# A change to a kernel

A Trainium2 kernel in Tile. Each change is traced through the code before it is run; then its result is given, and at the end why.

## The inputs

From the reference program:

~~~python
D_MODEL = 1024
BATCH = 1
SEQ = 512
DEPTH = 1
PLE_DIM = 256
EPS = 1e-6
NEG_INF = -1e30
N_Q_HEADS = 8
N_KV_HEADS = 2
HEAD_DIM = 64
Q_PER_KV = N_Q_HEADS // N_KV_HEADS
WINDOW = 128
BLOCK = 128
LRU_WIDTH = D_MODEL
LRU_BLOCKS = 8
LRU_BLOCK_DIM = LRU_WIDTH // LRU_BLOCKS
CONV_WIDTH = 4
LRU_C = 8.0
PEER_HEADS = 8
PEER_KEYS = 128
PEER_N_EXPERTS = PEER_KEYS * PEER_KEYS
PEER_QDIM = 256
PEER_HALF = PEER_QDIM // 2
PEER_TOPK = 16
PEER_CHUNK = 128
Q_W = N_Q_HEADS * HEAD_DIM
KV_W = N_KV_HEADS * HEAD_DIM
SPLIT_POINTS = (Q_W, Q_W + KV_W, Q_W + 2 * KV_W, Q_W + 2 * KV_W + LRU_WIDTH,
                Q_W + 2 * KV_W + 2 * LRU_WIDTH, Q_W + 2 * KV_W + 2 * LRU_WIDTH + D_MODEL)
IN_WIDTH = Q_W + 2 * KV_W + 2 * LRU_WIDTH + 2 * D_MODEL
kernel_name = "hybrid_swa_rglru_peer_block"
_drawn_inputs = setup_inputs
def setup_inputs(seed: int = 0) -> dict:
    key = jax.random.key(seed)
    ks = jax.random.split(key, 32)
    L, D = DEPTH, D_MODEL
    nrm = lambda k, shape, s: jax.random.normal(k, shape, jnp.float32) * s
    a0 = jax.random.uniform(ks[10], (L, LRU_WIDTH), jnp.float32, 0.9, 0.999)
    return {
        "x": nrm(ks[0], (BATCH, SEQ, D), 1.0),
        "p": nrm(ks[1], (L, BATCH, SEQ, PLE_DIM), 1.0),
        "norm_mix_g": 1.0 + nrm(ks[2], (L, D), 0.02),
        "w_in": nrm(ks[3], (L, D, IN_WIDTH), D ** -0.5),
        "attn_sink": nrm(ks[4], (L, N_Q_HEADS), 0.5),
        "conv_w": nrm(ks[5], (L, CONV_WIDTH, LRU_WIDTH), CONV_WIDTH ** -0.5),
        "conv_b": nrm(ks[6], (L, LRU_WIDTH), 0.02),
        "lru_wa": nrm(ks[7], (L, LRU_BLOCKS, LRU_BLOCK_DIM, LRU_BLOCK_DIM), LRU_BLOCK_DIM ** -0.5),
        "lru_ba": nrm(ks[8], (L, LRU_WIDTH), 0.02),
        "lru_wx": nrm(ks[9], (L, LRU_BLOCKS, LRU_BLOCK_DIM, LRU_BLOCK_DIM), LRU_BLOCK_DIM ** -0.5),
        "lru_bx": nrm(ks[11], (L, LRU_WIDTH), 0.02),
        "lru_lambda": jnp.log(a0) - jnp.log1p(-a0),
        "w_up_attn": nrm(ks[12], (L, Q_W, D), Q_W ** -0.5),
        "w_up_lru": nrm(ks[13], (L, LRU_WIDTH, D), LRU_WIDTH ** -0.5),
        "w_o": nrm(ks[14], (L, D, D), D ** -0.5),
        "norm_ffn_g": 1.0 + nrm(ks[15], (L, D), 0.02),
        "peer_wq": nrm(ks[16], (L, D, PEER_HEADS * PEER_QDIM), D ** -0.5),
        "peer_k1": nrm(ks[17], (L, PEER_KEYS, PEER_HALF), PEER_HALF ** -0.5),
        "peer_k2": nrm(ks[18], (L, PEER_KEYS, PEER_HALF), PEER_HALF ** -0.5),
        "peer_u": nrm(ks[19], (L, PEER_N_EXPERTS, D), D ** -0.5),
        "peer_v": nrm(ks[20], (L, PEER_N_EXPERTS, D), PEER_HEADS ** -0.5),
        "norm_ple_g": 1.0 + nrm(ks[21], (L, D), 0.02),
        "ple_w_gate": nrm(ks[22], (L, D, D), D ** -0.5),
        "ple_w_proj": nrm(ks[23], (L, PLE_DIM, D), PLE_DIM ** -0.5),
        "final_g": 1.0 + nrm(ks[24], (D,), 0.02),
    }
def setup_inputs(seed=0):
    import zlib
    import numpy as np
    out = dict(_drawn_inputs(seed))
    spreads = {}
    factors = {'norm_mix_g': 3.489,
     'attn_sink': 29.846,
     'lru_ba': 8.0,
     'lru_bx': 8.0,
     'norm_ple_g': 64.0,
     'final_g': 8.143,
     'conv_b': 3.363,
     'norm_ffn_g': 8.0}
    for name, (base, spread) in spreads.items():
        noise = np.random.default_rng([zlib.crc32(name.encode()), seed]).standard_normal(out[name].shape)
        drawn = base * np.exp(spread * noise) if base else spread * noise
        out[name] = __import__('jax').numpy.asarray(drawn.astype(out[name].dtype))
    for name, factor in factors.items():
        out[name] = (out[name] * factor).astype(out[name].dtype)
    return out
~~~

## The kernel

This version passes the check below. Parts that the changes do not touch are left out, as marked.

~~~python
import math
from contextlib import ExitStack
import concourse.bass as bass
import concourse.tile as tile
from concourse import mybir
# ... lines 6 to 11 stand in the diff
OP = mybir.AluOpType
AX = mybir.AxisListType
S, D = 512, 1024
NT = S // 128
KD = D // 128
EPS = 1e-6
NEG = -1e30
# ... lines 19 to 28 stand in the diff
IB = 4
@with_exitstack
def trunk_kernel(ctx: ExitStack, tc: tile.TileContext, x, xT, pT, small, sinkb, rows, w_in, w_ua, w_ul,
                 w_ab, w_o, w_q, k12, uT, vP, uN, w_pg, w_pp, out):
    nc = tc.nc
    G = ctx.enter_context(tc.tile_pool(name="glob", bufs=1))
    wsx = ExitStack()
    WS = wsx.enter_context(tc.tile_pool(name="wstream", bufs=2))
    DR = ctx.enter_context(tc.tile_pool(name="dram", bufs=1, space=bass.MemoryType.DRAM))
    PSUM = bass.MemoryType.PSUM
    ps_pool = [None]
    def bank(tag, bufs):
        return ps_pool[0].tile([128, 512], F32, name="b" + tag, tag=tag, bufs=bufs)
    def split(pool, src, n, tag, lo_eng=None, bufs=2):
        hi = pool.tile([128, n], F32R, name=tag + "h", tag=tag + "h", bufs=bufs)
        lo = pool.tile([128, n], F32R, name=tag + "l", tag=tag + "l", bufs=bufs)
        nc.scalar.activation(hi, src, AF.Copy)
        (lo_eng or nc.gpsimd).tensor_tensor(lo, src, hi.bitcast(F32), OP.subtract)
        return hi, lo
    def wload(src, lo_eng=None):
        raw = WS.tile([128, 1024], F32, name="wr", tag="wr", bufs=NWR)
        nc.sync.dma_start(raw, src)
        return split(WS, raw, 1024, "w", lo_eng)
    def mm3(ps, lh, ll, rh, rl, first, last):
        nc.tensor.matmul(ps, lh, rh, start=first, stop=False)
        nc.tensor.matmul(ps, lh, rl, start=False, stop=False)
        nc.tensor.matmul(ps, ll, rh, start=False, stop=last)
    sm = G.tile([128, 72], F32, name="sm")
    nc.scalar.dma_start(sm, small)
# ... lines 58 to 65 left out
    nc.vector.tensor_scalar(ident, iota, part, None, op0=OP.is_equal)
    def row_of(j):
        return bass.AP(tensor=rows.tensor, offset=rows.offset + j * D, ap=[[0, 128], [1, D]])
    def rstd_of(pool, srcs, tag, junks, parts=False):
# ... lines 70 to 73 left out
        if parts:
# ... lines 75 to 77 left out
            nc.vector.tensor_tensor(ssq, sq[0], sq[1], OP.add)
# ... lines 79 to 81 left out
        nc.vector.tensor_scalar(ms, ssq, 1.0 / D, EPS, op0=OP.mult, op1=OP.add)
        nc.vector.tensor_scalar(y, ms.bitcast(I32), 1, None, op0=OP.logical_shift_right)
        nc.vector.tensor_scalar(y, y, -1.0, float(0x5F3759DF), op0=OP.mult, op1=OP.add)
        yf = y.bitcast(F32)
        for c in (-3.0, -12.0, -768.0):
# ... lines 87 to 91 left out
            nc.vector.scalar_tensor_tensor(yf, t, c, yf, op0=OP.add, op1=OP.mult)
        nc.vector.tensor_scalar(o, yf, -1.0 / 8192, None, op0=OP.mult)
        return o
    def norm_tile(pool, src, row, xn, hi, lo, tag, pst):
        r = rstd_of(pool, [src], tag, [xn])
        nc.vector.scalar_tensor_tensor(xn, src, r, row, op0=OP.mult, op1=OP.mult)
        transposed(xn, hi, lo, pst)
    def transposed(xn, hi, lo, pst):
        for q in range(2):
            ps = bank(*pst)
# ... lines 102 to 104 left out
            o = slice(4 * q, 4 * q + 4)
            nc.scalar.activation(hi[:, o], pv, AF.Copy)
            nc.vector.tensor_tensor(lo[:, o], pv, hi[:, o].bitcast(F32), OP.subtract)
    wdram = DR.tile([128, TD // GRP, 128 * GRP], F32, name="wdram")
    hdram = DR.tile([NT, 128, D], F32, name="hdram")
    ppdram = DR.tile([NT, 128, D], F32, name="ppdram")
    gdram = DR.tile([KD, 2, 128, S], F32, name="gdram")
    pre = ExitStack()
    X = pre.enter_context(tc.tile_pool(name="xn", bufs=1))
    xh = X.tile([128, KD, S], F32R, name="xh")
    xl = X.tile([128, KD, S], F32R, name="xl")
    ath = X.tile([128, 4, S], F32R, name="ath")
    atl = X.tile([128, 4, S], F32R, name="atl")
    rech = X.tile([128, KD, S], F32R, name="rech")
    recl = X.tile([128, KD, S], F32R, name="recl")
    psa = pre.enter_context(tc.tile_pool(name="psa", bufs=1, space=PSUM))
    ps_pool[0] = psa
    PJ, AT, RI = ("pj", 3), ("at", 3), ("ri", 2)
    F_AT = {0: 6, 1: 3, 2: 3, 3: 3, 4: 1}
    plan = [("kqv", c) for c in range(6)]
    fill = [(c, j) for c in range(KD) for j in range(2)]
    for r in range(NT + 1):
        x0, x1, o0, o1 = 2 * r, 2 * r + 1, 2 * r - 2, 2 * r - 1
        n = F_AT[r]
        here = [("fill",) + fill.pop(0) for _ in range(n)]
# ... lines 130 to 166 left out
    def proj(ps):
        wh, wl = w_next()
# ... lines 169 to 171 left out
    with tc.tile_pool(name="xin", bufs=1) as XI:
# ... lines 173 to 196 left out
    with tc.tile_pool(name="att", bufs=1) as A, tc.tile_pool(name="lru", bufs=1) as L:
# ... lines 198 to 219 left out
        first = [bank(*PJ), bank(*PJ)]
# ... lines 221 to 235 left out
        ps = bank(*PJ)
# ... lines 237 to 239 left out
        ps = bank(*AT)
        for t in range(NT):
            ts = slice(t * 128, (t + 1) * 128)
# ... lines 243 to 269 left out
        def a_exp(n, i):
            _, kw, _, _ = kspan(n)
# ... lines 272 to 281 left out
        def a_pt(n, i):
            jp, g = divmod(i, 2)
            kb0, _, _, _ = kspan(n)
# ... lines 285 to 294 left out
        def a_out(n):
            kb0, _, tq, _ = kspan(n)
            pth, ptl = pts.pop(n)
            for g in range(2):
                po = bank(*AT)
# ... lines 300 to 340 left out
        def l_split(n):
            wr = L.tile([128, 256], F32, name="abr", tag="abr", bufs=2)
            nc.sync.dma_start(wr, w_ab[n])
            cs[n] = split(L, wr, 256, "ab", nc.vector) + split(L, xc[n], S, "c", nc.vector)
        def l_gates(n):
            wh, wl, ch, cl = cs.pop(n)
# ... lines 347 to 366 left out
        def l_scan(n):
# ... lines 368 to 370 left out
            nc.vector.tensor_tensor_scan(th, a, i, 0.0, OP.mult, OP.add)
        def l_gproj(n):
            pgs_[n] = bank(*PJ)
            proj(pgs_[n])
        def l_gelu(n):
            a, i, th = gt.pop(n)
            nc.scalar.activation(a, pgs_.pop(n), AF.Gelu_apprx_tanh)
            nc.vector.tensor_tensor(th, th, a, OP.mult)
            hsc[n] = th
        def l_rec(n):
            hs = hsc.pop(n)
            nc.scalar.activation(rech[:, n, :], hs, AF.Copy)
            nc.vector.tensor_tensor(recl[:, n, :], hs, rech[:, n, :].bitcast(F32), OP.subtract)
        def f_proj(c, j):
            ps = bank(*PJ)
            proj(ps)
            g = L.tile([128, S], F32, name="gf", tag="gf", bufs=2)
            nc.scalar.activation(g, ps, AF.Copy)
            nc.scalar.dma_start(gdram[c, j], g)
        run = {"l_proj": l_proj, "l_gproj": l_gproj, "fill": f_proj, "a_score": a_score, "a_exp": a_exp, "a_pt": a_pt,
               "a_out": a_out, "l_conv": l_conv, "l_split": l_split, "l_exp": l_exp, "l_scan": l_scan,
               "l_gelu": l_gelu, "l_rec": l_rec, "l_gates": l_gates}
        with tc.manual_schedule(engines={mybir.EngineType.Activation, mybir.EngineType.PE}):
            for op in plan[6:]:
                run[op[0]](*op[1:])
    R = ExitStack()
    M = R.enter_context(tc.tile_pool(name="mrg", bufs=1, side="right"))
    mh = M.tile([128, KD, S], F32R, name="mh")
    ml = M.tile([128, KD, S], F32R, name="ml")
# ... lines 400 to 402 left out
    with tc.tile_pool(name="mrgt", bufs=1) as MT:
        for c in range(KD):
            gt_ = MT.tile([128, 2, S], F32, name="gt", tag="gt", bufs=2)
            nc.sync.dma_start(gt_, gdram[c].rearrange("j p s -> p j s"))
            nc.scalar.activation(gt_, gt_, AF.Sigmoid)
            gs = [gt_[:, 0], gt_[:, 1]]
            raw = MT.tile([128, 512], F32, name="uar", tag="uar", bufs=2)
            nc.sync.dma_start(raw, w_ua[c])
            wh, wl = split(MT, raw, 512, "ua", nc.vector, bufs=1)
            pa = bank(*RI)
            for k in range(4):
                w = slice(k * 128, (k + 1) * 128)
                mm3(pa, wh[:, w], wl[:, w], ath[:, k, :], atl[:, k, :], k == 0, k == 3)
            wh, wl = w_next()
            pl = bank(*AT)
            for k in range(KD):
                w = slice(k * 128, (k + 1) * 128)
                mm3(pl, wh[:, w], wl[:, w], rech[:, k, :], recl[:, k, :], k == 0, k == KD - 1)
            nc.vector.tensor_tensor(gs[0], pa, gs[0], OP.mult)
            nc.vector.tensor_tensor(gs[1], pl, gs[1], OP.mult)
            nc.vector.tensor_tensor(gs[0], gs[0], gs[1], OP.add)
            nc.scalar.activation(mh[:, c, :], gs[0], AF.Copy)
            nc.vector.tensor_tensor(ml[:, c, :], gs[0], mh[:, c, :].bitcast(F32), OP.subtract)
    for t in range(NT):
        nc.scalar.dma_start(h_t[t], x[t * 128:(t + 1) * 128, :])
    pre.close()
    ctx_u = ExitStack()
    psu = ctx_u.enter_context(tc.tile_pool(name="psu", bufs=1, space=PSUM))
    psb = ExitStack()
    ps_pool[0] = psb.enter_context(tc.tile_pool(name="psb", bufs=1, space=PSUM))
    GB, HB = ("g", 4), ("h", 2)
    pos = [bank(*GB) for _ in range(NT)]
    for kp in range(4):
        wh, wl = wload(w_o[0, kp], nc.vector if kp % 2 else None)
        for kk in range(2):
            k = 2 * kp + kk
            w = slice(kk * 512, (kk + 1) * 512)
            for t in range(NT):
                ts = slice(t * 128, (t + 1) * 128)
                mm3(pos[t], mh[:, k, ts], ml[:, k, ts], wh[:, w], wl[:, w], k == 0, k == KD - 1)
    for t in range(NT):
        o = h_t[t][:, 0:512]
        nc.vector.tensor_tensor(o, pos[t], o, OP.add)
    for kp in range(4):
        raw = WS.tile([128, 1024], F32, name="wr", tag="wr", bufs=NWR)
        nc.sync.dma_start(raw, w_o[1, kp])
        rv = raw.rearrange("p (k c) -> p k c", k=2)
        o = slice(2 * kp, 2 * kp + 2)
        nc.scalar.activation(woh[:, o], rv, AF.Copy)
        nc.vector.tensor_tensor(wol[:, o], rv, woh[:, o].bitcast(F32), OP.subtract)
    DN = ExitStack()
    Q = DN.enter_context(tc.tile_pool(name="xn2", bufs=1))
    x2h = Q.tile([128, KD, S], F32R, name="x2h")
    x2l = Q.tile([128, KD, S], F32R, name="x2l")
    x2t = Q.tile([128, D], F32, name="x2t")
    with tc.tile_pool(name="nrm2", bufs=1) as T:
        row = T.tile([128, D], F32, name="row")
        nc.sync.dma_start(row, row_of(1))
        pr = T.tile([128, 2 * S], F32, name="pr")
        nc.scalar.dma_start(pr, pT)
        ph, pl = split(T, pr, 2 * S, "p", nc.vector, bufs=1)
        wpr = T.tile([128, 2 * D], F32, name="wpr")
        nc.scalar.dma_start(wpr, w_pp)
        wph, wpl = split(T, wpr, 2 * D, "wp", nc.vector, bufs=1)
        for t in range(NT):
            ts = slice(t * 128, (t + 1) * 128)
            ps = bank(*GB)
            for k in range(KD):
                mm3(ps, mh[:, k, ts], ml[:, k, ts], woh[:, k, :], wol[:, k, :], k == 0, k == KD - 1)
            o = h_t[t][:, 512:]
            nc.vector.tensor_tensor(o, ps, o, OP.add)
            nc.sync.dma_start(hdram[t], h_t[t])
            xn = x2t if t < NTG else T.tile([128, D], F32, name="hn", tag="hn", bufs=2)
            norm_tile(T, h_t[t], row, xn, x2h[:, :, ts], x2l[:, :, ts], "b", HB)
        for t in range(NT):
            for q in range(2):
                pp = bank(*GB)
                for k in range(2):
                    a = slice(k * S + t * 128, k * S + t * 128 + 128)
                    w = slice(k * D + q * 512, k * D + q * 512 + 512)
                    mm3(pp, ph[:, a], pl[:, a], wph[:, w], wpl[:, w], k == 0, k == 1)
                po = T.tile([128, 512], F32, name="po", tag="po", bufs=2)
                nc.scalar.activation(po, pp, AF.Copy)
                nc.sync.dma_start(ppdram[t, :, q * 512:(q + 1) * 512], po)
    R.close()
    actp = ctx.enter_context(tc.tile_pool(name="actp", bufs=1, side="right"))
    ug = actp.tile([128, 128], I32, name="ug")
    vg = actp.tile([128, 128], I32, name="vg")
# ... lines 491 to 498 stand in the diff
        for k in range(KD):
            c = slice(k * 128, (k + 1) * 128)
            mm3(ps, wh[:, c], wl[:, c], x2h[:, k, NTG * 128:], x2l[:, k, NTG * 128:], k == 0, k == KD - 1)
        u_gelu(e, ps)
    def u_gelu(e, ps):
        if AHEAD <= e < AHEAD + EXTRA:
            a = actx.tile([128, TD], F32, name="actx", tag="actx", bufs=EXTRA)
        else:
            a = actp.tile([128, TD], F32, name="act", tag="act", bufs=AHEAD)
        nc.scalar.activation(a, ps, AF.Gelu_apprx_tanh)
        acts[e] = a
    with tc.tile_pool(name="topk", bufs=1, side="right") as T:
        vals = T.tile([128, NT, 16, 16], F32, name="vals")
# ... lines 512 to 579 stand in the diff
                        c, w = L["cand"][:, h, :], L["cand2"][:, h, :]
                        nc.vector.max(top[t][:, h, 0:8], c)
                        nc.vector.max_index(posu[t][:, h, 0:8], top[t][:, h, 0:8], c)
                        nc.vector.match_replace(w, top[t][:, h, 0:8], c, -3.0e38)
# ... lines 584 to 641 stand in the diff
                    nc.vector.tensor_copy(vg, f)
                    return
# ... lines 644 to 656 stand in the diff
            t, q = NTG + n // 32, n % 32
            kind = PAT[n % len(PAT)]
            tr, trn = trs[t], trns[t]
            am = ams[n] = T2.tile([128, 4, 128], F32, name="am", tag="am" + kind, bufs=3 if kind == "P" else 2)
            for j, c in enumerate(range(4 * q, 4 * q + 4)):
                if kind == "A":
                    nc.scalar.activation(am[:, j, :], iota, AF.Abs, bias=trn[:, 0, c:c + 1])
                    nc.scalar.activation(am[:, j, :], am[:, j, :], AF.Relu, scale=trn[:, 1, c:c + 1],
                                         bias=tr[:, 2, c:c + 1])
                else:
                    (nc.vector if kind == "D" else nc.gpsimd).tensor_scalar(
                        am[:, j, :], iota, tr[:, 0, c:c + 1], tr[:, 2, c:c + 1], op0=OP.is_equal, op1=OP.mult)
        def b_make(n):
            t, q = NTG + n // 32, n % 32
            bm = bms[n] = T2.tile([128, 4, 128], F32, name="bm", tag="bm", bufs=4)
            nc.vector.tensor_tensor(bm, iota[:, None, :].to_broadcast([128, 4, 128]),
                                    trs[t][:, 1, 4 * q:4 * q + 4, None].to_broadcast([128, 4, 128]), OP.is_equal)
        def w_make(n):
            am, bm = ams.pop(n), bms.pop(n)
            pw = bank(*GB)
            for j in range(4):
                nc.tensor.matmul(pw[:, j * 128:(j + 1) * 128], am[:, j, :], bm[:, j, :], start=True, stop=True)
            tk = 4 * n
            if tk % GRP == 0:
                wst[0] = T2.tile([128, 128, GRP], F32, name="wst", tag="wst", bufs=2)
            o = tk % GRP
            nc.scalar.activation(wst[0][:, :, o:o + 4], pw.rearrange("p (t i) -> p i t", t=4), AF.Copy)
            if o + 4 == GRP:
                parts = [(0, IB), (IB, 128)] if n == NGRP - 1 else [(0, 128)]
# ... lines 686 to 724 stand in the diff
                for m in range(n, min(n + 7, NGRP)):
                    if m // 32 <= limit and m not in begun and m - n <= lead[PAT[m % len(PAT)]]:
                        begun.add(m)
                        a_make(m)
            nb = 0
            for n in range(NGRP):
                q, k = n % 32, n // 32
                have = k + (not later[k] and k + 1 < NTD)
                start(n, have)
# ... lines 734 to 743 stand in the diff
    psb.close()
    psy = ctx_u.enter_context(tc.tile_pool(name="psy", bufs=1, space=PSUM, reuse_waits="tile"))
    E = ctx.enter_context(tc.tile_pool(name="dense", bufs=1, side="right", reuse_waits="tile"))
    NG = 4
    def row_tile(name, tag, bufs):
        return E.tile([128, D], F32, name=name, tag=tag, bufs=bufs)
    vflat = vP.rearrange("a b d -> (a b) d")
    fetched = {}
    def g_fetch(j):
        src, idx, k = (uN, ug, j) if j < 128 else (vflat, vg, j - 128)
        b = row_tile("gb", "gb", NG)
        nc.gpsimd.indirect_dma_start(out=b, out_offset=None, in_=src,
                                     in_offset=bass.IndirectOffsetOnAxis(ap=idx[:, k:k + 1], axis=0))
        fetched[j] = b
    def g_use(j):
        b = fetched.pop(j)
        k = j % 128
        if j < 128:
            nc.vector.scalar_tensor_tensor(scr, b, 1.0, x2t, op0=OP.mult, op1=OP.mult, accum_out=dots[:, k:k + 1])
            if k == 127:
                nc.scalar.activation(cg, dots, AF.Gelu_apprx_tanh)
                nc.vector.tensor_tensor(cg, cg, gg, OP.mult)
        elif k == 0:
            nc.vector.tensor_scalar(yg, b, cg[:, 0:1], None, op0=OP.mult)
        else:
            nc.vector.scalar_tensor_tensor(yg, b, cg[:, k:k + 1], yg, op0=OP.mult, op1=OP.add)
    ys = [[psy.tile([128, 512], F32, name="y", tag="y", bufs=6) for _ in range(2)] for _ in range(NTD)]
    vs, vrs, hs, wts = {}, {}, {}, {}
    def wt_load(i):
        w = E.tile([128, TD // GRP, IB, GRP], F32, name="wt", tag="wt", bufs=2)
        nc.sync.dma_start(w.rearrange("p g i t -> p g (i t)"), wdram[:, :, i * IB * GRP:(i + 1) * IB * GRP])
        wts[i] = w
# ... lines 776 to 779 left out
    def v_split(e):
        vr = vrs.pop(e)
        vs[e] = split(E, vr, D, "v", nc.vector if e + AHEAD < 128 or e % 2 else nc.gpsimd)
    def h_make(e):
        a = acts.pop(e)
        hf = E.tile([128, TD], F32, name="hf", tag="hf", bufs=2)
        nc.vector.tensor_tensor(hf.rearrange("p (g t) -> p g t", t=GRP), a.rearrange("p (g t) -> p g t", t=GRP),
                                wts[e // IB][:, :, e % IB, :], OP.mult)
        hs[e] = split(E, hf, TD, "hx", nc.vector)
    def v_mm(e, t):
        (hh_, hl_), (vh, vl) = hs[e], vs[e]
        ts = slice(t * 128, (t + 1) * 128)
        for q in range(2):
            d = slice(q * 512, (q + 1) * 512)
            mm3(ys[t][q], hh_[:, ts], hl_[:, ts], vh[:, d], vl[:, d], e == 0, e == 127)
    def pw_load(c):
        raw = PW.tile([128, 1024], F32, name="wgr", tag="wgr", bufs=2)
        nc.sync.dma_start(raw, w_pg[c])
        nc.scalar.activation(wgh[:, c, :], raw, AF.Copy)
        nc.vector.tensor_tensor(wgl[:, c, :], raw, wgh[:, c, :].bitcast(F32), OP.subtract)
    def rate(e):
        return min(256, int(2.6 * (e + 1) - 1.4 * max(0, e + AHEAD - 127) - 1.3 * min(EXTRA, e + 1)))
    hs2, pjs, x3s, pgs = {}, {}, {}, {}
    def p_load(t):
        hs2[t] = row_tile("hh", "gb", NG)
        nc.sync.dma_start(hs2[t], hdram[t])
    def p_norm(t):
        h = hs2[t]
        if t < NTG:
            nc.vector.tensor_tensor(h, yg, h, OP.add)
        else:
            for q in range(2):
                d = slice(q * 512, (q + 1) * 512)
                nc.vector.tensor_tensor(h[:, d], ys[t - NTG][q], h[:, d], OP.add)
# ... lines 814 to 817 left out
    def p_trans(t):
        hn, hi, lo = x3s[t]
        transposed(hn, hi, lo, ("u", 2))
    def p_gate(t):
        _, hi, lo = x3s[t]
        pjs[t] = row_tile("pj", "vr", 4)
        nc.gpsimd.dma_start(pjs[t], ppdram[t])
        for q in range(2):
            d = slice(q * 512, (q + 1) * 512)
            pg = psy.tile([128, 512], F32, name="pg", tag="y", bufs=6)
            for k in range(KD):
                mm3(pg, hi[:, k, :], lo[:, k, :], wgh[:, k, d], wgl[:, k, d], k == 0, k == KD - 1)
            pgs[t, q] = pg
    def p_out(t):
        h = hs2[t]
        o = row_tile("o", "scr", 1)
        halves = [slice(q * 512, (q + 1) * 512) for q in range(2)]
        for q, d in enumerate(halves):
            sg = E.tile([128, 512], F32, name="sg2", tag="sg2", bufs=2)
            nc.scalar.activation(sg, pgs[t, q], AF.Sigmoid)
            nc.vector.tensor_tensor(sg, pjs[t][:, d], sg, OP.mult)
            nc.vector.tensor_tensor(h[:, d], h[:, d], sg, OP.add)
        r = rstd_of(E, [h[:, d] for d in halves], "d", [o[:, d] for d in halves], parts=True)
        for q, d in enumerate(halves):
            nc.vector.scalar_tensor_tensor(o[:, d], h[:, d], r, fgb[:, d], op0=OP.mult, op1=OP.mult)
            (nc.scalar if q else nc.sync).dma_start(out[t * 128:(t + 1) * 128, d], o[:, d])
    def v_tail():
        a, b, c = range(NTG, NT)
# ... lines 846 to 853 left out
        p_norm(b)
        p_trans(a)
        p_out(0)
        p_gate(a)
        p_norm(c)
        p_trans(b)
        p_out(a)
        p_gate(b)
        p_trans(c)
        p_out(b)
        p_gate(c)
        p_out(c)
# ... lines 866 to 875 stand in the diff
        cg = E.tile([128, 128], F32, name="cg")
        g0 = g1 = 0
        for e in range(128):
            if e % IB == 0 and e + IB < 128:
                wt_load(e // IB + 1)
            if e + 1 < 128:
                v_load(e + 2)
                v_split(e + 1)
                h_make(e + 1)
            if EXTRA <= e + 1 and e + AHEAD + 1 < 128:
                u_load(e + AHEAD + 1)
            if EXTRA <= e and e + AHEAD < 128:
                u_tile(e + AHEAD)
            if e + AHEAD == 127:
                DN.close()
                wsx.close()
                PW = ctx.enter_context(tc.tile_pool(name="plew", bufs=1))
                wgh = PW.tile([128, 8, 1024], F32R, name="wgh")
# ... lines 894 to 901 stand in the diff
                g_use(j)
            g1, g0 = g0, rate(e)
            if e == 119:
                nc.sync.dma_start(row, row_of(2))
                nc.sync.dma_start(fgb, row_of(3))
            if e == 120:
                for t in range(NT):
                    p_load(t)
            if e == 123:
                p_norm(0)
            if e < 126:
                for t in range(NTD):
                    v_mm(e, t)
        v_tail()
    ctx_u.close()
def _layout(inp):
# ... lines 918 to 920 left out
    def cols(v):
        return v.reshape(8, 128).T
# ... lines 923 to 927 left out
    o["xT"] = c(a["x"][0].T.reshape(KD, 128, S).transpose(1, 0, 2)).reshape(128, KD * S)
    o["pT"] = c(a["p"][0, 0].T.reshape(2, 128, S).transpose(1, 0, 2)).reshape(128, 2 * S)
    conv_w = a["conv_w"][0].T.reshape(8, 128, 4).transpose(1, 0, 2).reshape(128, 32)
    o["small"] = c(np.concatenate([cols(a[n][0]) for n in ("conv_b", "lru_ba", "lru_bx", "lru_lambda")] + [conv_w, cols(a["norm_mix_g"][0])],
# ... lines 932 to 942 left out
    o["w_q"] = ctiles(a["peer_wq"][0])
    o["k12"] = c(np.concatenate([a["peer_k1"][0].T, a["peer_k2"][0].T], axis=1))
    u = a["peer_u"][0]
    o["uT"] = c(u.reshape(128, 128, 8, 128).transpose(1, 3, 2, 0)).reshape(128, 128, 1024)
# ... lines 947 to 951 left out
def kernel(**inputs):
# ... lines 953 to 961 left out
    out = nc.dram_tensor("out_0_dram", (S, D), F32, kind="ExternalOutput").ap()
# ... lines 963 to 965 left out
    return r.results[0]["out_0_dram"].reshape(1, S, D)
~~~

## The check

Each version is built for the chip and then run in the instruction-level simulator with its race detector on. The run must end, and the outputs must be finite and agree with the reference within bounds. A version can fail by a data race, a semaphore race, a deadlock, NaN or inf, wrong values, a read of memory that it has not written, or a refusal by the build. The simulator fills memory that was never written with NaN and refuses most reads of bytes that still belong to an earlier tile. Tile gives a tile its slot at its first write; tiles of one tag take their slots in the order in which the code first writes them, while other ready work may be reordered; a deadlock over slots is found when the kernel is built.

## Change 1, to the kernel above

~~~diff
--- before.py
+++ after.py
@@ -6,6 +6,7 @@
 from concourse._compat import with_exitstack
 F32 = mybir.dt.float32
 F32R = mybir.dt.float32r
+BF16 = mybir.dt.bfloat16
 I32 = mybir.dt.int32
 U32 = mybir.dt.uint32
 AF = mybir.ActivationFunctionType
@@ -19,10 +20,10 @@
 NTG = 1
 NTD = NT - NTG
 TD = NTD * 128
-PAT = "DPPADPDP"
-EXTRA = 5
-AHEAD = 24
-F0, F1 = 5, 3
+PAT = "DPADPDAP"
+EXTRA = 3
+AHEAD = 20
+N4, F0 = 20, 4
 NCAND = 80
 NWR = 3
 GRP = 32
@@ -491,8 +492,15 @@
     gg = actp.tile([128, 128], F32, name="gg")
     actx = DN.enter_context(tc.tile_pool(name="actx", bufs=1))
     acts, us = {}, {}
+    uraw = {}
+    def u_raw(e):
+        uraw[e] = WS.tile([128, 1024], F32, name="wr", tag="wr", bufs=NWR)
+        nc.sync.dma_start(uraw[e], uT[e])
+    def u_split(e):
+        us[e] = split(WS, uraw.pop(e), 1024, "w", nc.vector)
     def u_load(e):
-        us[e] = wload(uT[e], nc.vector)
+        u_raw(e)
+        u_split(e)
     def u_tile(e):
         wh, wl = us.pop(e)
         ps = psu.tile([128, 512], F32, name="u", tag="u", bufs=2)[:, :TD]
@@ -512,68 +520,34 @@
         idxu = T.tile([128, NT, 16, 16], U32, name="idxu")
         x2f = T.tile([128, KD, TD], F32, name="x2f")
         order = list(range(NTG, NT)) + list(range(NTG))
-        tx = ExitStack()
-        T1 = tx.enter_context(tc.tile_pool(name="topk1", bufs=1, side="right"))
-        kr = T1.tile([128, 256], F32, name="kr")
-        nc.sync.dma_start(kr, k12)
-        k_h, k_l = split(T1, kr, 256, "k12", bufs=1)
-        for hh in range(16):
-            wh, wl = wload(w_q[hh])
-            ps = bank(*GB)
-            for k in range(KD):
-                c = slice(k * 128, (k + 1) * 128)
-                mm3(ps, wh[:, c], wl[:, c], x2h[:, k, :], x2l[:, k, :], k == 0, k == KD - 1)
-            qh2 = T1.tile([128, S], F32R, name="qh2", tag="qh2", bufs=2)
-            ql2 = T1.tile([128, S], F32R, name="ql2", tag="ql2", bufs=2)
-            nc.scalar.activation(qh2, ps, AF.Copy)
-            nc.vector.tensor_tensor(ql2, ps, qh2.bitcast(F32), OP.subtract)
-            pk = bank(*HB)
-            kk = slice((hh % 2) * 128, (hh % 2) * 128 + 128)
-            for t in order:
-                ts = slice(t * 128, (t + 1) * 128)
-                mm3(pk[:, ts], qh2[:, ts], ql2[:, ts], k_h[:, kk], k_l[:, kk], True, True)
-            sc = T1.tile([128, S], F32, name="sc", tag="sc", bufs=2)
-            nc.scalar.activation(sc, pk, AF.Copy)
-            for t in order:
-                s = sc[:, t * 128:(t + 1) * 128]
-                v, ix = vals[:, t, hh, :], idxu[:, t, hh, :]
-                w = T1.tile([128, 128], F32, name="mr", tag="mr", bufs=4)
-                nc.vector.max(v[:, 0:8], s)
-                nc.vector.max_index(ix[:, 0:8], v[:, 0:8], s)
-                nc.vector.match_replace(w, v[:, 0:8], s, -3.0e38)
-                nc.vector.max(v[:, 8:16], w)
-                nc.vector.max_index(ix[:, 8:16], v[:, 8:16], w)
-            if 4 <= hh < 4 + KD:
-                k = hh - 4
-                nc.vector.tensor_tensor(x2f[:, k], x2h[:, k, NTG * 128:].bitcast(F32),
-                                        x2l[:, k, NTG * 128:].bitcast(F32), OP.add)
-        tx.close()
-        tx = ExitStack()
-        T2 = tx.enter_context(tc.tile_pool(name="topk2", bufs=1, side="right", reuse_waits="tile"))
-        wst, top, posu, gs, trs, trns = {}, {}, {}, {}, {}, {}
+        top, posu, gs, trs, trns = {}, {}, {}, {}, {}
         def small(name, dt=F32):
-            return T2.tile([128, 128], dt, name=name, tag=name, bufs=1)
-        def topk2(t):
+            return T.tile([128, 128], dt, name=name, tag=name, bufs=1)
+        def topk2(t, cuts=((0, 8),)):
             steps = []
             do = steps.append
             L = {}
-            def begin():
-                L["idf"] = T2.tile([128, 16, 16], F32, name="idf", tag="idf", bufs=1)
-                nc.vector.tensor_copy(L["idf"], idxu[:, t])
-                L["ii"] = L["idf"].rearrange("p (h z) k -> p h z k", z=2)
-                vv = vals[:, t].rearrange("p (h z) k -> p h z k", z=2)
-                cand = L["cand"] = T2.tile([128, 8, NCAND], F32, name="cand", tag="cand", bufs=1)
-                L["cand2"] = T2.tile([128, 8, NCAND], F32, name="cand2", tag="cand2", bufs=1)
-                nc.vector.tensor_tensor(cand[:, :, 0:16], vv[:, :, 1, :], vv[:, :, 0, 0:1].to_broadcast([128, 8, 16]),
-                                        OP.add)
-                for a in range(1, 8):
-                    nc.vector.tensor_tensor(cand[:, :, 8 + 8 * a:16 + 8 * a], vv[:, :, 1, 0:8],
-                                            vv[:, :, 0, a:a + 1].to_broadcast([128, 8, 8]), OP.add)
-                nc.vector.tensor_tensor(cand[:, :, 72:80], vv[:, :, 0, 8:16],
-                                        vv[:, :, 1, 0:1].to_broadcast([128, 8, 8]), OP.add)
-                top[t] = T2.tile([128, 8, 16], F32, name="top", tag="top", bufs=1)
-                posu[t] = T2.tile([128, 8, 16], U32, name="posu", tag="posu", bufs=1)
-            do(begin)
+            def begin(lo, hi):
+                def run():
+                    if lo == 0:
+                        L["idf"] = T.tile([128, 16, 16], BF16, name="idf", tag="idf", bufs=1)
+                        L["ii"] = L["idf"].rearrange("p (h z) k -> p h z k", z=2)
+                        L["cand"] = T.tile([128, 8, NCAND], F32, name="cand", tag="cand", bufs=1)
+                        L["cand2"] = T.tile([128, 8, NCAND], F32, name="cand2", tag="cand2", bufs=1)
+                        top[t] = T.tile([128, 8, 16], F32, name="top", tag="top", bufs=1)
+                        posu[t] = T.tile([128, 8, 16], U32, name="posu", tag="posu", bufs=1)
+                    hs, n = slice(lo, hi), hi - lo
+                    nc.vector.tensor_copy(L["idf"][:, 2 * lo:2 * hi], idxu[:, t, 2 * lo:2 * hi])
+                    vv = vals[:, t].rearrange("p (h z) k -> p h z k", z=2)
+                    cand = L["cand"]
+                    nc.vector.tensor_tensor(cand[:, hs, 0:16], vv[:, hs, 1, :],
+                                            vv[:, hs, 0, 0:1].to_broadcast([128, n, 16]), OP.add)
+                    nc.vector.tensor_tensor(cand[:, hs, 16:72].rearrange("p h (a b) -> p h a b", b=8),
+                                            vv[:, hs, 1, None, 0:8].to_broadcast([128, n, 7, 8]),
+                                            vv[:, hs, 0, 1:8, None].to_broadcast([128, n, 7, 8]), OP.add)
+                    nc.vector.tensor_tensor(cand[:, hs, 72:80], vv[:, hs, 0, 8:16],
+                                            vv[:, hs, 1, 0:1].to_broadcast([128, n, 8]), OP.add)
+                return run
             def heads(h0):
                 def run():
                     for h in (h0, h0 + 1):
@@ -584,58 +558,54 @@
                         nc.vector.max(top[t][:, h, 8:16], w)
                         nc.vector.max_index(posu[t][:, h, 8:16], top[t][:, h, 8:16], w)
                 return run
-            for h0 in range(0, 8, 2):
-                do(heads(h0))
             def soft0():
-                g = gg if t < NTG else T2.tile([128, 128], F32, name="g", tag="g", bufs=2)
+                g = gg if t < NTG else T.tile([128, 128], F32, name="g", tag="g", bufs=2)
                 gs[t] = g
                 g3 = g.rearrange("p (h k) -> p h k", h=8)
                 nc.vector.tensor_tensor(g3, top[t], top[t][:, :, 0:1].to_broadcast([128, 8, 16]), OP.subtract)
                 nc.scalar.activation(g, g, AF.Exp)
-            do(soft0)
-            def place():
-                q8u = small("q8u", U32)
-                po = posu[t].rearrange("p h k -> p (h k)")
-                nc.vector.tensor_scalar(q8u, po, 3, None, op0=OP.logical_shift_right)
-                pf, q8, ov, aa, bb = small("pf"), small("q8"), small("ov"), small("aa"), small("bb")
-                nc.vector.tensor_copy(pf, po)
-                nc.vector.tensor_copy(q8, q8u)
-                nc.vector.tensor_scalar(ov, pf, 72.0, 0.0, op0=OP.subtract, op1=OP.max)
-                nc.vector.tensor_scalar(aa, q8, 1.0, 0.0, op0=OP.subtract, op1=OP.max)
-                nc.vector.tensor_tensor(aa, aa, ov, OP.add)
-                nc.vector.scalar_tensor_tensor(bb, q8, -8.0, pf, op0=OP.mult, op1=OP.add)
-                nc.vector.tensor_scalar(q8, q8, 1.0, 8.0, op0=OP.is_equal, op1=OP.mult)
-                nc.vector.tensor_tensor(bb, bb, q8, OP.add)
-                nc.vector.tensor_tensor(bb, bb, ov, OP.subtract)
-                L["ab"] = aa, bb
-            do(place)
+            def place(lo, hi):
+                def run():
+                    if lo == 0:
+                        L["w"] = small("q8u", U32), [small(n_) for n_ in ("pf", "q8", "ov", "aa", "bb")]
+                        L["ab"] = L["w"][1][3:]
+                    o = slice(16 * lo, 16 * hi)
+                    po = posu[t].rearrange("p h k -> p (h k)")[:, o]
+                    q8u, (pf, q8, ov, aa, bb) = L["w"][0][:, o], [x_[:, o] for x_ in L["w"][1]]
+                    nc.vector.tensor_scalar(q8u, po, 3, None, op0=OP.logical_shift_right)
+                    nc.vector.tensor_copy(pf, po)
+                    nc.vector.tensor_copy(q8, q8u)
+                    nc.vector.tensor_scalar(ov, pf, 72.0, 0.0, op0=OP.subtract, op1=OP.max)
+                    nc.vector.tensor_scalar(aa, q8, 1.0, 0.0, op0=OP.subtract, op1=OP.max)
+                    nc.vector.tensor_tensor(aa, aa, ov, OP.add)
+                    nc.vector.scalar_tensor_tensor(bb, q8, -8.0, pf, op0=OP.mult, op1=OP.add)
+                    nc.vector.tensor_scalar(q8, q8, 1.0, 8.0, op0=OP.is_equal, op1=OP.mult)
+                    nc.vector.tensor_tensor(bb, bb, q8, OP.add)
+                    nc.vector.tensor_tensor(bb, bb, ov, OP.subtract)
+                return run
             def soft1():
                 g = gs[t]
                 g3 = g.rearrange("p (h k) -> p h k", h=8)
-                sg = T2.tile([128, 8], F32, name="sgs", tag="sgs", bufs=2)
+                sg = T.tile([128, 8], F32, name="sgs", tag="sgs", bufs=2)
                 nc.vector.tensor_reduce(sg, g3, AX.X, OP.add)
                 nc.vector.reciprocal(sg, sg)
                 nc.vector.tensor_tensor(g3, g3, sg[:, :, None].to_broadcast([128, 8, 16]), OP.mult)
-            do(soft1)
             def pick(z, part):
                 def run():
                     if part == 0:
-                        L["i", z] = T2.tile([128, 128], F32, name=f"i{z}", tag=f"i{z}", bufs=1)
+                        L["i", z] = T.tile([128, 128], F32, name=f"i{z}", tag=f"i{z}", bufs=1)
                     hs = slice(4 * part, 4 * part + 4)
-                    eq = T2.tile([128, 4, 16, 16], F32, name="eq", tag="eq", bufs=1)
+                    eq = T.tile([128, 4, 16, 16], BF16, name="eq", tag="eq", bufs=1)
                     ab3 = L["ab"][z].rearrange("p (h k) -> p h k", h=8)[:, hs]
                     nc.vector.tensor_tensor(eq, iota[:, None, None, 0:16].to_broadcast([128, 4, 16, 16]),
                                             ab3[:, :, :, None].to_broadcast([128, 4, 16, 16]), OP.is_equal)
                     nc.vector.tensor_tensor(eq, eq, L["ii"][:, hs, z, None, :].to_broadcast([128, 4, 16, 16]), OP.mult)
                     nc.vector.tensor_reduce(L["i", z].rearrange("p (h k) -> p h k", h=8)[:, hs], eq, AX.X, OP.add)
                 return run
-            for z in range(2):
-                for part_ in range(2):
-                    do(pick(z, part_))
             def end():
                 i0, i1 = L["i", 0], L["i", 1]
                 if t < NTG:
-                    f = T2.tile([128, 128], F32, name="fi", tag="fi", bufs=1)
+                    f = T.tile([128, 128], F32, name="fi", tag="fi", bufs=1)
                     nc.vector.scalar_tensor_tensor(f, i0, 128.0, i1, op0=OP.mult, op1=OP.add)
                     nc.vector.tensor_copy(ug, f)
                     nc.vector.scalar_tensor_tensor(f, i1, 128.0, i0, op0=OP.mult, op1=OP.add)
@@ -644,13 +614,131 @@
                 ps = bank(*HB)
                 for j, src in enumerate((i0, i1, gs[t])):
                     nc.tensor.transpose(ps[:, j * 128:(j + 1) * 128], src, ident)
-                tr = trs[t] = T2.tile([128, 3, 128], F32, name="tr", tag="tr", bufs=2)
+                tr = trs[t] = T.tile([128, 3, 128], F32, name="tr", tag="tr", bufs=2)
                 pv = ps[:, 0:384].rearrange("p (j t) -> p j t", j=3)
                 nc.scalar.activation(tr, pv, AF.Copy)
-                trn = trns[t] = T2.tile([128, 2, 128], F32, name="trn", tag="trn", bufs=2)
+                trn = trns[t] = T.tile([128, 2, 128], F32, name="trn", tag="trn", bufs=2)
                 nc.scalar.activation(trn, pv[:, 0:3:2], AF.Copy, scale=-1.0)
+            for lo, hi in cuts:
+                do(begin(lo, hi))
+                for h0 in range(lo, hi, 2):
+                    do(heads(h0))
+                if hi == 8:
+                    do(soft0)
+                do(place(lo, hi))
+                for part_ in range(lo // 4, hi // 4):
+                    do(pick(0, part_))
+                    do(pick(1, part_))
+            do(soft1)
             do(end)
             return steps
+        NF = N4
+        raws, filled, loaded, fps = {}, [0], [0], {}
+        def f_load():
+            if loaded[0] < NF:
+                tag = ("wr", "wr", "wr", "wh", "wl")[loaded[0] % 5]
+                if tag == "wr":
+                    raw = WS.tile([128, 1024], F32, name=tag, tag=tag, bufs=NWR)
+                else:
+                    raw = WS.tile([128, 1024], F32R, name=tag, tag=tag, bufs=2).bitcast(F32)
+                raws[loaded[0]] = raw
+                nc.sync.dma_start(raw, uT[loaded[0]])
+                loaded[0] += 1
+        def fill(upto):
+            while filled[0] < min(upto, NF * KD):
+                e, k = divmod(filled[0], KD)
+                if k == 0:
+                    fps[0] = psu.tile([128, 512], F32, name="u", tag="u", bufs=2)[:, :TD]
+                nc.tensor.matmul(fps[0], raws[e][:, k * 128:(k + 1) * 128], x2f[:, k, :], start=k == 0,
+                                 stop=k == KD - 1)
+                if k == KD - 1:
+                    raws.pop(e)
+                    f_load()
+                    u_gelu(e, fps[0])
+                filled[0] += 1
+        tx = ExitStack()
+        T1 = tx.enter_context(tc.tile_pool(name="topk1", bufs=1, side="right"))
+        first = topk2(NTG, ((0, 4), (4, 8)))
+        with tc.manual_schedule():
+            kr = T1.tile([128, 256], F32, name="kr")
+            nc.sync.dma_start(kr, k12)
+            k_h, k_l = split(T1, kr, 256, "k12", lo_eng=nc.vector, bufs=1)
+            wraw, ws, qs, scs = {}, {}, {}, {}
+            def q_load(hh):
+                if hh < 16:
+                    wraw[hh] = WS.tile([128, 1024], F32, name="wr", tag="wr", bufs=NWR)
+                    nc.sync.dma_start(wraw[hh], w_q[hh])
+            def q_split(hh):
+                if hh < 16:
+                    ws[hh] = split(WS, wraw.pop(hh), 1024, "w")
+            def q_proj(hh):
+                wh, wl = ws.pop(hh)
+                ps = bank(*GB)
+                for k in range(KD):
+                    c = slice(k * 128, (k + 1) * 128)
+                    mm3(ps, wh[:, c], wl[:, c], x2h[:, k, :], x2l[:, k, :], k == 0, k == KD - 1)
+                qh2 = T1.tile([128, S], F32R, name="qh2", tag="qh2", bufs=2)
+                ql2 = T1.tile([128, S], F32R, name="ql2", tag="ql2", bufs=2)
+                nc.scalar.activation(qh2, ps, AF.Copy)
+                nc.vector.tensor_tensor(ql2, ps, qh2.bitcast(F32), OP.subtract)
+                qs[hh] = qh2, ql2
+            def q_keys(hh):
+                qh2, ql2 = qs.pop(hh)
+                pk = bank(*HB)
+                kk = slice((hh % 2) * 128, (hh % 2) * 128 + 128)
+                for t in order:
+                    ts = slice(t * 128, (t + 1) * 128)
+                    mm3(pk[:, ts], qh2[:, ts], ql2[:, ts], k_h[:, kk], k_l[:, kk], True, True)
+                scs[hh] = T.tile([128, S], F32, name="sc", tag="sc", bufs=4)
+                nc.scalar.activation(scs[hh], pk, AF.Copy)
+            def topk1(hh, t):
+                def run():
+                    s = scs[hh][:, t * 128:(t + 1) * 128]
+                    v, ix = vals[:, t, hh, :], idxu[:, t, hh, :]
+                    w = T.tile([128, 128], F32, name="mr", tag="mr", bufs=4)
+                    nc.vector.max(v[:, 0:8], s)
+                    nc.vector.max_index(ix[:, 0:8], v[:, 0:8], s)
+                    nc.vector.match_replace(w, v[:, 0:8], s, -3.0e38)
+                    nc.vector.max(v[:, 8:16], w)
+                    nc.vector.max_index(ix[:, 8:16], v[:, 8:16], w)
+                return run
+            rest = []
+            q_load(0)
+            q_load(1)
+            q_split(0)
+            for hh in range(16):
+                q_load(hh + 2)
+                q_split(hh + 1)
+                room = 6.4
+                if hh >= 2:
+                    topk1(hh - 2, NTG)()
+                    room -= 1.4
+                    rest += [(hh - 2, topk1(hh - 2, t)) for t in order[1:]]
+                if hh < KD:
+                    nc.vector.tensor_tensor(x2f[:, hh], x2h[:, hh, NTG * 128:].bitcast(F32),
+                                            x2l[:, hh, NTG * 128:].bitcast(F32), OP.add)
+                if hh >= 10 and len(first) > 9:
+                    first.pop(0)()
+                    room -= 2.5
+                while rest and (room > 0 or rest[0][0] <= hh - 5):
+                    rest.pop(0)[1]()
+                    room -= 1.4
+                q_proj(hh)
+                if hh:
+                    q_keys(hh - 1)
+            for _ in range(2):
+                f_load()
+            fill(4)
+            q_keys(15)
+            topk1(14, NTG)()
+            while len(first) > 9:
+                first.pop(0)()
+            topk1(15, NTG)()
+            rest += [(hh, topk1(hh, t)) for hh in (14, 15) for t in order[1:]]
+        tx.close()
+        tx = ExitStack()
+        T2 = tx.enter_context(tc.tile_pool(name="topk2", bufs=1, side="right", reuse_waits="tile"))
+        wst = {}
         NGRP = NTD * 32
         ams, bms = {}, {}
         def a_make(n):
@@ -686,39 +774,15 @@
                 for i0, i1 in parts:
                     nc.sync.dma_start(wdram[:, tk // GRP, i0 * GRP:i1 * GRP],
                                       wst[0][:, i0:i1].rearrange("p i t -> p (i t)"))
-        NF = AHEAD + EXTRA
-        raws, filled, loaded, fps = {}, [0], [0], {}
-        def f_load():
-            if loaded[0] < NF:
-                tag = ("wr", "wr", "wr", "wh", "wl")[loaded[0] % 5]
-                if tag == "wr":
-                    raw = WS.tile([128, 1024], F32, name=tag, tag=tag, bufs=NWR)
-                else:
-                    raw = WS.tile([128, 1024], F32R, name=tag, tag=tag, bufs=2).bitcast(F32)
-                raws[loaded[0]] = raw
-                nc.sync.dma_start(raw, uT[loaded[0]])
-                loaded[0] += 1
-        def fill(upto):
-            while filled[0] < min(upto, NF * KD):
-                e, k = divmod(filled[0], KD)
-                if k == 0:
-                    fps[0] = psu.tile([128, 512], F32, name="u", tag="u", bufs=2)[:, :TD]
-                nc.tensor.matmul(fps[0], raws[e][:, k * 128:(k + 1) * 128], x2f[:, k, :], start=k == 0,
-                                 stop=k == KD - 1)
-                if k == KD - 1:
-                    raws.pop(e)
-                    f_load()
-                    u_gelu(e, fps[0])
-                filled[0] += 1
         with tc.manual_schedule():
-            for _ in range(NWR + 2):
+            for _ in range(NWR):
                 f_load()
-            steps = topk2(NTG)
-            for step in steps[:-1]:
+            for k, step in enumerate(first):
+                fill((F0 * KD * (k + 1)) // len(first))
                 step()
-            fill(F0 * KD)
-            steps[-1]()
             later = [topk2(NTG + 1), topk2(NTG + 2), [s_ for t in range(NTG) for s_ in topk2(t)]]
+            later[0] = [f_ for _, f_ in rest] + later[0]
+            size = [len(x_) for x_ in later]
             lead = {"P": 6, "A": 3, "D": 2}
             begun = set()
             def start(n, limit):
@@ -734,10 +798,15 @@
                 while nb <= min(n + 2, NGRP - 1) and nb // 32 <= have:
                     b_make(nb)
                     nb += 1
-                if q % 2 == 0 and later[k] and (k < 2 or q >= 2):
+                while later[k] and len(later[k]) * 24 > size[k] * (23 - q):
                     later[k].pop(0)()
+                if n == NGRP - 12:
+                    u_raw(NF)
+                    u_raw(NF + 1)
+                if n == NGRP - 4:
+                    u_split(NF)
                 w_make(n)
-                fill(F0 * KD + (n + 1) * (NF - F0 - F1) * KD // NGRP)
+                fill(F0 * KD + (n + 1) * (NF - F0) * KD // NGRP)
             assert not any(later)
             fill(NF * KD)
         tx.close()
@@ -866,10 +935,16 @@
     ps_pool[0] = psu
     with tc.manual_schedule():
         v_load(0)
+        wt_load(0)
         v_load(1)
-        wt_load(0)
+        u_split(N4 + 1)
+        u_tile(N4)
         v_split(0)
+        u_raw(N4 + 2)
+        u_split(N4 + 2)
+        u_tile(N4 + 1)
         h_make(0)
+        u_tile(N4 + 2)
         scr = row_tile("scr", "scr", 1)
         yg = E.tile([128, D], F32, name="yg")
         dots = E.tile([128, 128], F32, name="dots")
@@ -894,8 +969,8 @@
                 wgl = PW.tile([128, 8, 1024], F32R, name="wgl")
                 row = PW.tile([128, D], F32, name="row")
                 fgb = PW.tile([128, D], F32, name="fgb")
-            if e + AHEAD > 127 and (e + AHEAD) % 3 == 0 and (e + AHEAD - 128) // 3 < 8:
-                pw_load((e + AHEAD - 128) // 3)
+            if e + AHEAD > 127 and e % 2 == 0 and (e + AHEAD - 128) // 2 < 8:
+                pw_load((e + AHEAD - 128) // 2)
             for j in range(g0, rate(e)):
                 g_fetch(j)
             for j in range(g1, g0):
~~~

### Trace

1. The hunks in order.
- `BF16` is added.
- `PAT` changes; `EXTRA` 5→3, `AHEAD` 24→20; `N4, F0 = 20, 4`; `F1` goes.
- `u_load` is cut into `u_raw` and `u_split` (tags wr, wh, wl).
- The first top-k loop is removed; the `topk2` tiles move from T2 to T; `begin` and `place` take head ranges; `idf` and `eq` become bf16; seven adds become one 4-D add.
- `f_load` and `fill` move up with `NF = N4`; the top-k loop is rebuilt under `manual_schedule`, with `sc` (bufs=4) and `mr` in T and a deferred list `rest`.
- W-making block: three preloads, the steps of `first`, a new pop rule for `later`, `u_raw(20)`, `u_raw(21)`, `u_split(20)`.
- Dense prologue: `u_tile` 20, 21, 22.
- `pw_load` gets a new condition.

2. New operands. Is the 4-D add equal to the old loop? Column 16+8a'+b gets `vv[h,1,b] + vv[h,0,1+a']`; the old column 8+8a+b with a=a'+1 is the same. Are the bf16 values exact? `idf` holds indices 0..127 and `eq` holds 0, 1 or an index; bf16 holds integers to 256 exactly. The `tensor_reduce` reads bf16 and writes the fp32 `i{z}` tile, one nonzero term per sum. All operands are in SBUF on VectorE.

3. Steps of `first`. Cut (0,4): begin, heads(0), heads(2), place, pick(0,0), pick(1,0): 6. Cut (4,8): begin, heads(4), heads(6), soft0, place, two picks: 7. With soft1 and end the total is 15. `len(first) > 9` allows six pops, at hh=10..15, which is exactly the first cut. `begin(0,4)` at hh=10 reads `vals[:, 1, 0:8]`, written by `topk1(hh - 2, NTG)` at hh=2..9. The second cut reads entries 8..15, last written by `topk1(15, NTG)()` before `tx.close()`. `place(0,4)` writes columns 0:64 of `aa` and `bb`; the part-0 picks read heads 0:4, the same columns. `x2f[:, hh]` is written for hh 0..7, before `fill(4)`.

4. Tag `sc`, four slots. `scs[j]` is first written in `q_keys(j)` at the end of iteration j+1, and needs the slot of `scs[j-4]` = `scs[hh-5]`. Its readers are `topk1(j-4, t)` for four t. Are all of them issued before the write? The clause `rest[0][0] <= hh - 5` forces them out before `q_proj(hh)`.
- hh=2: room 5.0, three entries of tile 0 added and all popped. The same holds to hh=9.
- hh=10: room 6.4−1.4−2.5 = 2.5; pops at 2.5 and 1.1; left [8].
- hh=11: left [9,9]. hh=12: left [10,10,10]. hh=13: left [10,11,11,11]; 10 ≤ 8 is false.
- hh=14: adds 12×3, pops 10 and 11; left [11,11,12,12,12]. `q_keys(13)` needs `scs[9]`, finished at hh=12.
- hh=15: adds 13×3, pops 11, 11; left [12×3, 13×3]. `q_keys(14)` needs `scs[10]`, finished at hh=14.
- `q_keys(15)` needs `scs[11]`, whose readers were issued at hh=15.

Tiles 12..15 are then live, four in four slots, and no later `sc` tile exists. If room rounds differently the counts do not move, since 2.5−2.8 is clearly negative.

5. Tags wr, wh, wl in the query loop. `q_load(hh + 2)` takes the wr slot of raw hh−1, split at iteration hh−2. `q_split(hh + 1)` writes wh tile hh+1 into the slot of tile hh−1, read by `q_proj(hh-1)` one iteration earlier. After the loop two `f_load` calls take the slots of q13 and q14, both split. `fill(4)` reads `raws[0]`, k=0..3. Tiles 2, 3, 4 load later into wr (slot of q15), wh and wl (slots of split 14, read by `q_proj(14)`). No write waits on a later instruction.

6. Fill rotation. Finishing tile e loads tile e+5, same tag. For wr tiles the order is 0,1,2,5,6,7,10: tile 5 takes the slot of tile 0, just consumed. The psu tag "u" tile opened by `fill(4)` stays open across `q_keys(15)`, which uses `bank(*HB)` of pool psb, a different tile and bank. `fill((32*(k+1))//9)` gives 3, 7, …, 32; the value 3 is below `filled` = 4 and does nothing.

7. `u_raw(20)` and `u_raw(21)` at n=84. Before them the fill level is 32 + 84·128//96 = 144, so tiles 0..17 are complete. The last wr tiles are 15, 16, 17, all consumed, so both loads find slots. `u_split(20)` at n=92: level 32 + 92·128//96 = 154, tile 18 complete, tile 19 at k=2. The wh order is 8, 13, 18, split 20: it takes the slot of 13. The wl order is 9, 14, 19, split 20: slot of 14, consumed. At n=95 the level is 160 = `NF * KD`. `u_split(21)` then takes the slots of 18 and 19, both done. `u_split(22)` needs the slots of split 20, and `u_tile(N4)` is written before it.

8. Activation slots. Tiles 0..19 fill the 20 `act` slots; 20, 21, 22 satisfy `AHEAD <= e < AHEAD + EXTRA` and fill the three `actx` slots. In the main loop e=2 loads u23 and e=3 runs `u_tile(23)`, whose `act` slot is that of tile 0, freed by `h_make(0)`. The last is e=107, `u_tile(127)`, loaded at e=106. Every e in 0..127 is made once.

9. The `later` lists. `topk2` with the default cut has 1+4+1+1+4+2 = 13 steps. `later[0]` has 12+13 = 25, since `rest` holds 12, 13, 14, 15 three times each. The pop rule empties each list at q=23, where the right side is 0, so `assert not any(later)` holds. Tile 2's `begin` follows all `rest` entries in the list, and tiles 3 and 0 come later still, so every `vals` entry is written before it is read.

10. Tags `tr` and `trn`, two slots. `trs[2]` is made at n=23, `trs[3]` at n=55 and takes the slot of `trs[1]`, last read for group 31. `have` rises only once `later[k]` is empty, so `start` and `b_make` do not touch `trs[t]` early. For k=2, `k + 1 < NTD` is false and the limit stays 2. The single-slot tags (`cand`, `top`, `i0`) are used one token tile after another, each closed by its `end`. `g` for tile 3 reuses the slot of tile 1, transposed long before.

11. `pw_load`. It needs e ≥ 108, e even, (e−108)//2 < 8: e=108..122 gives c=0..7, each once. `PW` opens at e=107. The first reader, `p_gate`, is in `v_tail` or later; lines 846 to 853 are left out. `rate(127)` = 332.8 − 28 − 3.9 = 300, capped at 256; `rate(110)` = 288.6 − 4.2 − 3.9 = 280, so all 256 gathers are fetched and used before `p_norm(0)` at e=123.

12. Space. Pool T gains `sc` 8 KiB, `mr` 2 KiB and roughly 19 KiB of `topk2` tiles, now live beside T1. Against that, `act` drops 4×1.5 KiB, `actx` 2×1.5 KiB, `eq` halves, T1 loses 6 KiB and T2 loses its `topk2` tiles. In the T2 phase the net is about +10 −9 −2.5 KiB, near zero. In the T1 phase the growth is about 14 KiB, but T1 (3 + 8 KiB) is smaller than T2 (`am` 14, `bm` 8, `wst` 32 KiB), so that phase is not the peak.

13. Weighing. No slot cycle, unwritten read or index mismatch was found. The riskiest new access is the write of `scs[15]` into the slot of `scs[11]`, and the deferred reads of `scs[12..15]` after `tx.close()`. The first is closed by the pops at hh=15 in `while rest and (room > 0 or rest[0][0] <= hh - 5)`, the second by `T.tile(... tag="sc", bufs=4)` living in T. The forecast is a pass.

Verdict before the run: it passes the check (chance of passing: 72 in 100).

### Result

The version passed the check. It also gave the right result on a Trainium2 chip.

## Why change 1 passed

A near version read memory that it had not written, or went out of bounds:

~~~text
RuntimeError: Attempt to read data for sbuf tensor wgh_14794 (id: 2361) accessed memory that's potentially conflicting with
  - x2h_3035 (line 456, id: 450)
~~~

From that version to this one:

~~~diff
--- before.py
+++ after.py
@@ -970,6 +970,6 @@
                 row = PW.tile([128, D], F32, name="row")
                 fgb = PW.tile([128, D], F32, name="fgb")
-            if e + AHEAD > 127 and (e + AHEAD) % 3 == 0 and (e + AHEAD - 128) // 3 < 8:
-                pw_load((e + AHEAD - 128) // 3)
+            if e + AHEAD > 127 and e % 2 == 0 and (e + AHEAD - 128) // 2 < 8:
+                pw_load((e + AHEAD - 128) // 2)
             for j in range(g0, rate(e)):
                 g_fetch(j)
~~~

It holds because every column block of `wgh` and `wgl` gets its first write inside the `e` loop. `pw_load(c)` is their only writer, one `c` of eight per call, and `p_gate` reads `wgh[:, k, d]` for all k in 0..7. The change lowers `AHEAD` to 20, which moves the window: `PW` opens at e=107 and loads can run for e=108..127. The line `e % 2 == 0 and (e + AHEAD - 128) // 2 < 8` fires at e=108, 110, …, 122 and gives c=0..7.

The near version kept the step of 3. There e+20 runs 128..147, with multiples of 3 at 129, 132, 135, 138, 141, 144, 147: c=0..6, seven loads. `wgh[:, 7, :]` is never written. `PW` opens right after `DN.close()` and `wsx.close()`, and the message shows `wgh_14794` overlapping `x2h_3035`, so the read met bytes of that earlier tile; the reader is likely the k=7 matmul in `p_gate`. With `AHEAD` = 24 the same line reached 150 and gave c=7, which protected the earlier kernel.

The rule, that each slice read needs a writer under its own name, comes from the code's count and the message. On a chip the near version would likely multiply by stale `x2h` bytes (not run).

The trace in hindsight. Step 11 decided it: eight loads, c=0..7, at e=108..122. Step 13 ranked `scs[15]` as riskiest, while the near run failed at `wgh`.

Step 11's arithmetic of `rate(127)` and `rate(110)` holds on a recount: 332.8−28−3.9 = 300.9 and 288.6−4.2−3.9 = 280.5, both truncating as stated, so it stands. Step 10's "`g` for tile 3 reuses the slot of tile 1" also holds. Two counts are false. Step 9 says the pop rule empties each list at q=23. That is so only for `later[0]` with its 25 entries; the two 13-step lists give up their last step at q=22, where 24 > 13·1. Step 10 therefore misplaces `trs[3]`: it is made at n=54, not n=55. Neither slip changes the result, since every list is empty before the assert and group 31, the last reader of `trs[1]`, still comes earlier.

Step 11 rested on left-out lines for the first `p_gate`; step 12 rested on estimated sizes. The build settles the space doubt and the slot rotations of `sc`, wr, wh and wl.

To carry over. When a change moves a lookahead constant such as `AHEAD`, recount every modular load condition that depends on it and list the indices it produces against the slices the reader takes, above all for a tile in a pool opened over freed space.
